# A change to a kernel

A Trainium2 kernel in raw Bass. Each change is traced through the code before it is run; then its result is given, and at the end why.

## The inputs

From the reference program:

~~~python
D_MODEL = 1024
BATCH = 1
SEQ = 512
DEPTH = 2
DEC_BATCH = 8
DEC_SEQ = 8
PAST_LEN = 4096
PAGE_SIZE = 128
EXPAND = 2
D_MIX = EXPAND * D_MODEL
HEAD_DIM = 64
H_A = D_MIX // (2 * HEAD_DIM)
H_B = D_MIX // (2 * HEAD_DIM)
H_KV_B = 2
R_B = H_B // H_KV_B
A_PATTERNS = ((128, 1), (512, 4), (2048, 16))
A_WINDOW = 2048
CMP_BLOCK = 32
CMP_HIDDEN = 128
SLC_BLOCK = 64
SLC_TOPN = 16
SLC_QBLOCK = 64
WIN_B = 512
WIN_QBLOCK = 128
C_DK = 128
C_DV = 128
H_C = D_MIX // C_DK
C_CHUNK = 64
N_EVEN = (DEPTH + 1) // 2
N_ODD = DEPTH // 2
ALPHA = (2 * DEPTH) ** 0.25
BETA = (8 * DEPTH) ** -0.25
SCALE = HEAD_DIM ** -0.5
LN_EPS = 1e-5
RMS_EPS = 1e-6
NEG = -1e30
FORCE = 1e4
AB_SIZES = (H_A * HEAD_DIM,) * 4 + (H_B * HEAD_DIM,) + (H_KV_B * HEAD_DIM,) * 6 + (H_B * HEAD_DIM, 3 * H_B)
AB_COLS = sum(AB_SIZES)
AB_OFFSETS = tuple(int(o) for o in np.cumsum(AB_SIZES)[:-1])
AB_VALUE_SLOTS = (2, 6, 8, 10)
kernel_name = 'hybrid_dilated_nsa_hgrn2_step'
~~~

The reference program's inputs, by name, type and shape:

~~~text
x_prompt: float32 [1, 512, 1024]
x_sample: float32 [8, 8, 1024]
cache_a_k: float32 [1, 8, 2048, 16, 64]
cache_a_v: float32 [1, 8, 2048, 16, 64]
cache_b_cmp_k: float32 [1, 320, 128, 2, 64]
cache_b_cmp_v: float32 [1, 320, 128, 2, 64]
cache_b_slc_k: float32 [1, 320, 128, 2, 64]
cache_b_slc_v: float32 [1, 320, 128, 2, 64]
cache_b_win_k: float32 [1, 8, 512, 2, 64]
cache_b_win_v: float32 [1, 8, 512, 2, 64]
state_c: float32 [1, 8, 16, 128, 128]
page_table: int32 [8, 32]
w_in_ab: float32 [1, 1024, 6960]
w_out_ab: float32 [1, 2048, 1024]
cmp_pe_k: float32 [1, 32, 64]
cmp_w1_k: float32 [1, 2048, 128]
cmp_w2_k: float32 [1, 128, 64]
cmp_pe_v: float32 [1, 32, 64]
cmp_w1_v: float32 [1, 2048, 128]
cmp_w2_v: float32 [1, 128, 64]
w_in_c: float32 [1, 1024, 8192]
c_norm_g: float32 [1, 2048]
w_out_c: float32 [1, 2048, 1024]
lb_param: float32 [2, 2048]
ln_g: float32 [2, 1024]
ln_b: float32 [2, 1024]
~~~

## The kernel

This version passes the check below. Parts that the changes do not touch are left out, as marked.

~~~python
from contextlib import ExitStack
import numpy as np
import concourse.bass as bass
from concourse import mybir
ALU = mybir.AluOpType
ACT = mybir.ActivationFunctionType
AX_X = mybir.AxisListType.X
F32 = mybir.dt.float32
I32 = mybir.dt.int32
U32 = mybir.dt.uint32
P = 128
D_MODEL = 1024
KD = D_MODEL // P
SEQ = 512
NB = 8
NT = 8
TS = NB * NT
TOK = SEQ + TS
# ... lines 19 to 22 left out
KVB = 2
RB = HB // KVB
# ... lines 25 to 28 left out
CB = 32
# ... lines 30 to 43 left out
KC, VC, KS, VS, KW, VW = 5120, 5248, 5376, 5504, 5632, 5760
# ... lines 45 to 52 left out
class Space:
# ... lines 54 to 67 left out
    def sb(self, name, shape, dt=F32):
        return self.stack.enter_context(self.nc.sbuf_tensor(f"{self.tag}_{name}", shape, dt))
    def bank(self, name, shape=(P, 512)):
        return self.stack.enter_context(self.nc.psum_tensor(f"{self.tag}_{name}", list(shape), F32))
# ... lines 72 to 74 left out
    def pool_dma_sem(self, name):
        return Space.kept.enter_context(self.nc.semaphore(f"{self.tag}_{name}"))
def turn_tokens(nc, rows, xT, ident, ident_in, page_loads, page_rows, ahead):
    with Space(nc, "t0") as s:
        x = s.sb("x", [P, TILES + 1, D_MODEL])
        turned = [s.bank(f"turned{b}", (P, 4, P)) for b in range(4)]
        x_ready = [s.sem(f"x_ready{m}") for m in range(TILES + 1)]
        turn_done, copied, ident_ready, pages_ready = (s.sem(n) for n in ("turn_done", "copied", "ident_ready", "pages_ready"))
        with nc.Block() as block:
# ... lines 84 to 108 left out
            def _(dve):
# ... lines 110 to 116 left out
                idx, pages, per, rest = page_rows
# ... lines 118 to 126 left out
    kind, c0, n, which, i = unit
# ... lines 128 to 133 left out
def project_ab(nc, xT, main, main_in, w_in, z, qT, gT, kv, kv_b, sgl, cmp_weights, pe_bias, pTc, vd, zs, ident, d, moved):
    NU, HALF = len(AB_UNITS), SEQ // 2
# ... lines 136 to 149 left out
        kind, c0, n, which, i = AB_UNITS[u]
# ... lines 151 to 167 left out
    with Space(nc, "pab") as s:
# ... lines 169 to 176 left out
        w2 = s.sb("second", [CHID, 3, HD])
# ... lines 178 to 184 left out
        turned, blocks_read, hid_done, h_ready, hid_read, m_done, kc_ready, vc_ready = (
            s.sem(n) for n in ("turned", "blocks_read", "hid_done", "h_ready", "hid_read", "m_done", "kc_ready", "vc_ready"))
# ... lines 187 to 195 left out
        with nc.Block() as block:
# ... lines 197 to 213 left out
            def _(pe):
# ... lines 215 to 257 left out
                def turn_weights():
                    pe.wait_ge(p_ready, 1)
                    for g in range(KVB):
                        for m in range(TILES):
                            last = nc.tensor.transpose(bC[g][:, m * P:(m + 1) * P],
                                                       sc[:, m, g * HG:(g + 1) * HG, :].rearrange("p h n -> p (h n)"), ident[:, :])
                        last.then_inc(t_done, 1)
# ... lines 265 to 292 left out
                def product(u, i, left, right, bank, first):
                    n = width(u)
                    if AB_UNITS[u][0] in "qg":
                        for k in range(4):
                            last = nc.tensor.matmul(bank[:, 0:HALF], left[:, k, 0:n], right[:, k, :], start=(first and k == 0), stop=(k == 3),
                                                    skip_group_check=True)
# ... lines 299 to 523 left out
    def rows_stored(engine):
# ... lines 525 to 543 left out
    def vector(self, dve, line, m, n, x, acc, half_done=None):
        nc = self.nc
        for half in range(2):
# ... lines 547 to 562 left out
def attend_prompt(nc, qT, gT, kv, kv_b, sgl, pTc, vd, ident, bias_p, out, n_moved, move_rows, all_moved, early, early_rows, ahead):
    UNITS = [("A", p, p) for p in range(8)] + [(kind, r, 8 + r) for r in range(RB) for kind in "SW"]
    NU, NJ = len(UNITS), TILES * len(UNITS)
    KEYS_OF = {u for u, (kind, p, grp) in enumerate(UNITS) if kind == "A" or p == 0}
    LAG, RING, TURNED, BEHIND = 3, 4, 4, 5
    ORDER = (1, 3, 0, 2)
    with Space(nc, "ap") as s:
# ... lines 570 to 573 left out
        pT = [s.sb(f"pT{u}", [P, 2 * SEQ]) for u in range(TURNED)]
        nmax, den, rden = (s.sb(n, [P, RING, 2]) for n in ("nmax", "den", "rden"))
        bS = [[s.bank(f"bS{u}{h}") for h in range(2)] for u in range(2)]
        bT = [s.bank(f"bT{h}") for h in range(2)]
        bO = [s.bank(f"bO{u}") for u in range(2)]
        bias_in = [s.sem(f"bias_in{u}") for u in range(2)]
        t_done, t_read = ([s.sem(f"{n}{h}") for h in range(2)] for n in ("t_done", "t_read"))
        s_done, s_read, exp_done, den_ready, p_ready, key_ready, pv_done, o_read = (
# ... lines 582 to 604 left out
        with nc.Block() as block:
# ... lines 606 to 625 left out
            def _(pe):
# ... lines 627 to 663 left out
                def weigh(i):
                    u, m, cols = job(i)
                    kind, p, grp = UNITS[u]
                    pe.wait_ge(t_read[0], place[i] + 1)
                    pe.wait_ge(t_read[1], i + 1)
                    out = bO[grp % 2]
                    if i % TILES == 0:
                        if kind != "W" and grp >= 2:
                            pe.wait_ge(o_read, grp - 1)
                        if kind == "S":
                            for h in range(2):
                                nc.tensor.matmul(out[HD * h:HD * h + HD, :], vd[:, h, p, :], pTc[h][:, :], start=True, stop=False)
                    for j in range(m + 1):
                        for h in range(2):
                            if kind == "A":
                                own = kv[1][:, j, p * P + HD * h:p * P + HD * h + HD]
                            else:
                                c = {"S": VS - KC, "W": VW - KC}[kind] + HD * h
                                own = kv_b[:, j, c:c + HD]
                            last = nc.tensor.matmul(out[HD * h:HD * h + HD, m * P:(m + 1) * P], own, pT[i % TURNED][:, h * cols + j * P:h * cols + (j + 1) * P],
                                                    start=(kind == "A" and j == 0), stop=(j == m and (kind == "A" or kind == "W" and i % TILES == TILES - 1)))
                    last.then_inc(pv_done, 1)
# ... lines 686 to 721 left out
            def _(dve):
                for i in STEPS:
                    if 0 <= i < NJ:
# ... lines 725 to 728 left out
                        for h in range(2):
# ... lines 730 to 733 left out
                            nc.vector.tensor_tensor_reduce(out=sc[i % RING][h][:, 0:cols], in0=bS[i % 2][h][:, 0:cols],
                                                           in1=bias[grp % 2][:, h, SEQ - cols:SEQ], scale=-1.0, scalar=3e38,
                                                           op0=ALU.add, op1=ALU.min,
                                                           accum_out=nmax[:, i % RING, h:h + 1]).then_inc(s_read, 1)
# ... lines 738 to 742 left out
                    if 0 <= i - LAG < NJ:
# ... lines 744 to 748 left out
                        nc.vector.tensor_copy(half_of(j, 1), bT[1][:, 0:cols].rearrange("p (b q) -> p b q", q=HD)).then_inc(t_read[1], 1)
                    if 0 <= i - BEHIND - 1 < NJ and (i - BEHIND - 1) % TILES == TILES - 1:
                        u = (i - BEHIND - 1) // TILES
                        kind, p, grp = UNITS[u]
                        if kind != "S":
                            dve.wait_ge(pv_done, TILES * u + TILES)
                            g = gT[0 if kind == "A" else 1][:, p, :]
                            nc.vector.tensor_tensor(g, bO[grp % 2][:, :], g, ALU.mult).then_inc(o_read, 1)
                dve.wait_ge(o_read, 16)
            @block.gpsimd
            def _(pool):
                for i in range(NJ):
# ... lines 761 to 763 left out
                    for h in range(2):
# ... lines 765 to 767 left out
                        nc.gpsimd.tensor_scalar(at, at, rden[:, i % RING, h:h + 1], gate, ALU.mult, ALU.mult).then_inc(p_ready, 1)
# ... lines 769 to 774 left out
        sp.wait_ge(stored, 16 * 16)
    return out_stored
def merge_ahead(h, w_rows, ahead):
# ... lines 778 to 784 stand in the diff
        w_rest, hT_rest = s.sb("w", [P, 8 - MERGE_W, D_MODEL]), s.sb("hT", [P, 16 - MERGE_H, SEQ])
        w = ([ahead[:, k * D_MODEL:(k + 1) * D_MODEL] for k in range(MERGE_W)] + [w_rest[:, k, :] for k in range(8 - MERGE_W)]
             + [a[:, k * D_MODEL:(k + 1) * D_MODEL] for a in arena[1:] for k in range(4)])
        hT = [ahead[:, MERGE_W * D_MODEL + k * SEQ:MERGE_W * D_MODEL + (k + 1) * SEQ] if k < MERGE_H else hT_rest[:, k - MERGE_H, :] for k in range(16)]
        ins, gl = s.sb("ins", [n, 6, D_MODEL]), s.sb("gl", [n, 3, HB])
# ... lines 790 to 796 stand in the diff
            s.sem(x) for x in ("in_ready", "x_ready", "sig_ready", "ha_ready", "hb_ready", "pool_line", "dve_line"))
        turn_done, turn_copied, y_done, ys_done, y2_ready, normed, ahead_free = (
            s.sem(x) for x in ("turn_done", "turn_copied", "y_done", "ys_done", "y2_ready", "normed", "ahead_free"))
        w_rows = w_out.rearrange("e r c -> (e r) c")
        ORDER = (0, 1, TILES, 2, 3)
        with nc.Block() as block:
            @block.sync
            def _(sp):
# ... lines 805 to 819 left out
                sp.dma_start(x1[:, 0:TILES, :], x_prompt.rearrange("(m p) c -> p m c", p=P)).then_inc(x_ready, 16)
                sp.dma_start(x1[0:n, TILES, :], x_sample).then_inc(x_ready, 16)
# ... lines 822 to 824 left out
                def keep_rows(i):
                    m = ORDER[i]
                    sp.wait_ge(normed, i + 1)
                    sp.dma_start(kept_rows[m], x1[:, m, :]).then_inc(kept_in[m // 2], 16)
# ... lines 829 to 861 left out
            def _(pool):
                pool.wait_ge(sig_ready, 2)
                Line(pool, pool_line)(nc.gpsimd.tensor_tensor(sig[:, 0, :], sig[:, 0, :], ins[:, 0, :], ALU.mult))
                nc.gpsimd.tensor_tensor(ins[:, 2, :], ins[:, 2, :], sig[:, 0, :], ALU.mult).then_inc(ha_ready, 1)
            @block.vector
            def _(dve):
# ... lines 868 to 875 left out
                nc.vector.tensor_tensor(ins[:, 1, :].rearrange("p (r g d) -> p g r d", g=KVB, d=HD),
                                        ins[:, 3, :].rearrange("p (g r d) -> p g r d", g=KVB, d=HD),
                                        sig[:, 1, :].rearrange("p (g r d) -> p g r d", g=KVB, d=HD), ALU.mult).then_inc(hb_ready, 1)
                dve.wait_ge(norm.gain_ready, 32)
                dve.wait_ge(x_ready, 32)
                for i, m in enumerate(ORDER):
# ... lines 882 to 887 left out
                    norm.vector(dve, line, i, k, x1[:, m, :], acc[m % 2] if m < TILES else (acc_s, y2), half_done)
                    nc.vector.tensor_tensor(x1[0:k, m, :], norm.r[0:k, :], norm.bias[0:k, :], ALU.add).then_inc(normed, 1)
                    dve.wait_ge(normed, i + 1)
            @block.tensor
            def _(pe):
                def place(f):
                    if f >= 3:
                        pe.wait_ge(turn_copied, f - 2)
# ... lines 896 to 903 stand in the diff
                        last.then_inc(ahead_free, 1)
                def turn(i):
                    m = ORDER[i]
# ... lines 907 to 914 left out
                pe.wait_ge(ahead_in, 16 * (MERGE_W + MERGE_H))
                for k in range(16):
                    if k >= MERGE_H:
                        pe.wait_ge(w_in[k], 16 * ((0 if k < MERGE_W else 1 if k < 8 else 2) + 1))
# ... lines 919 to 956 left out
def attend_and_compress(nc, z, cache_k, cache_v, o, on, ident, consts, arena, late, ring_in, new_in_ring,
                        pools, idx, weights, pe_bias, w1_first, w1_first_in, x_first, x_first_in, kc, vc, qd, kT_new_b, loads, next_rows, first, first_in, h_stored):
    NP, NF, NK, RING, BEHIND = HA // 2, 5, 10, 6, 8
    KEYS = NK * P + NT
    QUAD = 4 * NT
    NU, QUARTERS, EACH = 2 * NB, 4, CB // 4
# ... lines 963 to 978 left out
    fills = [("Q",)]
# ... lines 980 to 990 left out
    number = {f: n for n, f in enumerate(fills)}
# ... lines 992 to 996 left out
    with Space(nc, "sa") as s_:
# ... lines 998 to 1002 left out
        kT_new = s_.sb("kT_new", [P, NP, TS])
# ... lines 1004 to 1006 left out
        pT, pT_new = s_.sb("pT", [P, NK, P]), s_.sb("pT_new", [NT, P])
# ... lines 1008 to 1013 left out
        x = [x_first, s_.sb("x1", [P, CB, P])]
        bT = [[s_.bank(f"bT{w}{half}") for half in range(2)] for w in range(2)]
        bS, bO = s_.bank("bS"), s_.bank("bO")
        bH = [s_.bank(f"bH{g}") for g in range(KVB)]
        slot_in = ring_in + [s_.sem("slot_in5")]
        turned, copied = ([s_.sem(f"{n}{u}") for u in range(2)] for n in ("turned", "copied"))
# ... lines 1020 to 1022 left out
        new_in, bias_ready, zeroed, scored, s_read, max_ready, exp_done = (
            s_.sem(n) for n in ("new_in", "bias_ready", "zeroed", "scored", "s_read", "max_ready", "exp_done"))
        den_ready, weighed, o_read, wide_ready, on_ready = (s_.sem(n) for n in ("den_ready", "weighed", "o_read", "wide_ready", "on_ready"))
# ... lines 1026 to 1029 left out
        with nc.Block() as block:
# ... lines 1031 to 1098 left out
            def _(pe):
# ... lines 1100 to 1133 left out
                def turn_weights(b, i):
                    pair = pair_of("W", b, i)
                    if i == 0:
                        pe.wait_ge(exp_done, b + 1)
                    tiles = range(8 * i, min(8 * i + 8, NK))
                    for t in tiles:
                        for half in range(2):
                            r = slice(HD * half, HD * half + HD)
                            last = nc.tensor.transpose(pair[half][:, t % 8 * HD:(t % 8 + 1) * HD], sc[b % 2][r, t * P:(t + 1) * P], ident[r, r])
                            if i == 0 and t == 7:
                                last.then_inc(turned[half], 1)
                    if i == 1:
                        for half in range(2):
                            r = slice(HD * half, HD * half + HD)
                            nc.tensor.transpose(pair[half][0:NT, 2 * HD:3 * HD], sc[b % 2][r, NK * P:KEYS], ident[r, r]).then_inc(turned[half], 1)
                def weigh(n):
                    b, f = divmod(n, NF)
                    if f == 0:
                        both(pe, copied, number["W", b, 1] + 1)
                        pe.wait_ge(new_in, 16 * b + 16)
                        if b >= 1:
                            pe.wait_ge(o_read, b)
                        for c in range(4):
                            rows, cols = slice(QUAD * c, QUAD * (c + 1)), slice(4 * HD * c, 4 * HD * (c + 1))
                            nc.tensor.matmul(bO[rows, 0:4 * HD], pT_new[:, rows], v_new[:, cols], start=True, stop=False)
                    at = place["V", n]
                    pe.wait_ge(slot_in[at % RING], 16 * (at // RING) + 16)
                    for t in range(2):
                        for c in range(4):
                            rows, cols = slice(QUAD * c, QUAD * (c + 1)), slice(4 * HD * c, 4 * HD * (c + 1))
                            last = nc.tensor.matmul(bO[rows, 0:4 * HD], pT[:, 2 * f + t, rows], ring[at % RING][:, t, cols],
                                                    start=False, stop=(f == NF - 1 and t == 1))
                    last.then_inc(weighed, 1)
# ... lines 1167 to 1325 left out
            def _(dve):
# ... lines 1327 to 1354 left out
                for s in range(STEPS):
# ... lines 1356 to 1359 left out
                    if s == 0:
                        nc.vector.memset(qd[:, :, :, :, :], 0.0).then_inc(zeroed, 1)
# ... lines 1362 to 1369 left out
                    if f == 0 and 1 <= b <= NB:
                        add_bias(b - 1, 2)
                        dve.wait_ge(s_read, 3 * b)
# ... lines 1373 to 1386 left out
                    if s == 3:
                        n = number["B",]
                        dve.wait_ge(turned[1], n + 1)
                        nc.vector.tensor_copy(kT_new_b[:, :, :].rearrange("p j t -> p (j t)"), bT[n % 2][1][:, 0:2 * TS]).then_inc(copied[1], 1)
                copy_result(dve, nc.vector.tensor_copy, 1, NU - 1)
    def out_stored(sp):
# ... lines 1393 to 1399 stand in the diff
    halves = ((slice(0, HD), slice(HD, P)), (slice(HD, P), slice(0, HD)))
    pool_rows = [p.rearrange("e n (s c) g d -> (e n s) (c g d)", c=CB) for p in pools]
    wk, wv = (c.rearrange("e b (p c) g d -> (e b) p c (g d)", c=4) for c in (win_k, win_v))
    with Space(nc, "sb") as s:
        xk, xv = ([x, y] for x, y in zip(first, second))
# ... lines 1405 to 1408 left out
        sc_w, pc = s.sb("sc_w", [P, 4 * P + NT]), s.sb("pc", [P, P])
        pT = [s.sb(f"pT{u}", [P, KVB, EACH, HD]) for u in range(2)]
# ... lines 1411 to 1413 left out
        base, slope_c, slope_x, bias_new, bias_w, group = consts
        score, score2, top, carrier = s.sb("score", [P, NSEL]), s.sb("score2", [P, NSEL]), s.sb("top", [P, 8]), s.sb("carrier", [1, 4])
        drop = s.sb("drop", [P, NSEL - 1, 2])
        ad, ad_x = s.sb("ad", [P, P]), s.sb("ad_x", [P, P])
        low, low_w, nmax, cmax = s.sb("low", [P, 9]), s.sb("low_w", [P, 2]), s.sb("nmax", [P, 3]), s.sb("cmax", [P, 1])
        low2, low_x, den2, den_x = s.sb("low2", [P, 2]), s.sb("low_x", [P, 1]), s.sb("den2", [P, 2]), s.sb("den_x", [P, 1])
# ... lines 1420 to 1427 stand in the diff
        lower_copied, scored, s_read, weighed, o_done, o_read = (
            s.sem(n) for n in ("lower_copied", "scored", "s_read", "weighed", "o_done", "o_read"))
        c_done, cmax_ready, c_exp, pc_ready, g_done, sel_read, ad_ready, bd_ready = (
            s.sem(n) for n in ("c_done", "cmax_ready", "c_exp", "pc_ready", "g_done", "sel_read", "ad_ready", "bd_ready"))
        max_ready, exp_done, line_sem = (s.sem(n) for n in ("max_ready", "exp_done", "line"))
        fills = []
        for b in range(-1, NB + 1):
            mine, before, after = 0 <= b < NB, b >= 1, b + 1 < NB
            for kind, j in (("K", 0), ("K", 1), ("P", 0), ("K", 2), ("P", 1), ("K", 3), ("Pc", 0), ("P", 2), ("W", 0), ("P", 3), ("Pw", 0)):
                if kind in "KW" and mine:
                    fills.append((kind, b, j))
                if kind in ("P", "Pw") and before:
                    fills.append((kind, b - 1, j))
# ... lines 1441 to 1447 stand in the diff
            engine.wait_ge(upper_copied[upper[n]], sum(e == upper[n] for e in upper[:n + 1]))
        def wait_turns(engine, *fill):
            for half in range(2):
                engine.wait_ge(turned[half], number[fill] + 1)
        def score_no(b, j):
            return len(SCORES) * b + SCORES.index(j)
        with nc.Block() as block:
# ... lines 1455 to 1479 left out
            def _(pool):
                def gather(b, x, rows, ready):
                    pool.indirect_dma_start(x[b % 2][:, :, :].rearrange("p c k -> p (c k)"), None, rows,
                                            bass.IndirectOffsetOnAxis(ap=idx[:, b:b + 1], axis=0)).then_inc(ready[b % 2], 16)
# ... lines 1484 to 1486 left out
                def distances(b):
                    pool.wait_ge(ad_ready, b + 1)
                    for j in range(TC):
                        if b >= 1:
                            pool.wait_ge(s_read, score_no(b - 1, j) + 1)
# ... lines 1492 to 1504 left out
            def _(pe):
# ... lines 1506 to 1543 left out
                def scores_of_two(b, j):
                    n = score_no(b, j)
                    if n >= 1:
                        pe.wait_ge(s_read, n)
                    wait_copies(pe, number["K", b, j // 2])
# ... lines 1549 to 1554 left out
                def turn_weights(b, j):
                    pe.wait_ge(exp_done, 5 * b + j + 1)
                    turn(("P", b, j), [sc[b % 2][:, NT + (EACH * j + t) * P:NT + (EACH * j + t + 1) * P] for t in range(EACH)])
                def turn_window(b):
                    pe.wait_ge(exp_done, 5 * b + 5)
                    turn(("Pw", b, 0), [sc_w[:, t * P:(t + 1) * P] for t in range(4)], (False, True))
                    bank = bT[number["Pw", b, 0] % 2][0]
                    nc.tensor.transpose(bank[0:NT, 2 * P:3 * P], sc[b % 2][:, 0:NT], ident[:, :])
                    nc.tensor.transpose(bank[0:NT, 3 * P:4 * P], sc_w[:, 4 * P:4 * P + NT], ident[:, :]).then_inc(turned[0], 1)
                def weigh(b, j):
                    if j == 0:
                        pe.wait_ge(xv_in[b % 2], 16 * (b // 2) + 16)
                        if b >= 1:
                            pe.wait_ge(o_read, b)
                    wait_copies(pe, number["P", b, j])
                    for t in range(EACH):
                        for g in range(KVB):
                            r = slice(HD * g, HD * g + HD)
                            last = nc.tensor.matmul(bO[r, HD:2 * HD], pT[j % 2][:, g ^ (t // 4), t, :], xv[b % 2][:, EACH * j + t, r],
                                                    start=(j == 0 and t == 0), stop=False)
                    last.then_inc(weighed, 1)
                def weigh_rest(b):
                    wait_copies(pe, number["Pc", b, 0])
                    wait_copies(pe, number["Pw", b, 0])
                    for g in range(KVB):
                        r = slice(HD * g, HD * g + HD)
                        nc.tensor.matmul(bO[r, HD:2 * HD], pT_n[:, 0, r], v_new[b % 2][:, 0, r], start=False, stop=True)
                    for t in range(4):
                        for g in range(KVB):
                            r = slice(HD * g, HD * g + HD)
                            nc.tensor.matmul(bO[r, 2 * HD:3 * HD], pT_w[:, g, t, :], xwv[b % 2][:, t, r], start=(t == 0), stop=False)
                    for g in range(KVB):
                        r = slice(HD * g, HD * g + HD)
                        nc.tensor.matmul(bO[r, 2 * HD:3 * HD], pT_n[:, 1, r], v_new[b % 2][:, 1, r], start=False, stop=True)
                    for g in range(KVB):
# ... lines 1590 to 1595 stand in the diff
                    if after:
                        blocks(b + 1)
                    if mine:
# ... lines 1599 to 1604 stand in the diff
                        keys(b, 2)
                        scores_of_two(b, 2)
                    if after:
                        groups(b + 1)
                    if before:
                        weigh(b - 1, 0)
                        turn_weights(b - 1, 1)
# ... lines 1612 to 1634 left out
            def _(act):
                def lower_keys(b, j):
# ... lines 1637 to 1640 left out
                    nc.scalar.copy(kT[:, 1024 * j:1024 * (j + 1)].rearrange("p (t n) -> p t n", n=P)[:, :, 0:HD],
                                   bT[n % 2][0][:, :].rearrange("p (t n) -> p t n", n=HD)).then_inc(lower_copied, 1)
                def lower_window(b):
                    n = number["W", b, 0]
# ... lines 1645 to 1647 left out
                    nc.scalar.copy(kT_w[:, :].rearrange("p (t n) -> p t n", n=P)[:, :, 0:HD],
                                   bT[n % 2][0][:, 0:4 * HD].rearrange("p (t n) -> p t n", n=HD)).then_inc(lower_copied, 1)
                def copy_weights(b, j):
# ... lines 1651 to 1657 stand in the diff
                    n = number["Pc", b, 0]
                    for half, done in ((0, lower_copied), (1, upper_copied[0])):
                        act.wait_ge(turned[half], n + 1)
                        nc.scalar.copy(pT_c[b % 3][:, HD * half:HD * half + HD], bT[n % 2][half][:, 0:HD]).then_inc(done, 1)
                def copy_window(b):
                    n = number["Pw", b, 0]
# ... lines 1664 to 1666 left out
                    nc.scalar.copy(pT_w[:, 1, :, :].rearrange("p t q -> p (t q)"), bT[n % 2][1][:, 0:4 * HD]).then_inc(upper_copied[0], 1)
                    act.wait_ge(turned[0], n + 1)
                    nc.scalar.copy(pT_w[:, 0, :, :].rearrange("p t q -> p (t q)"), bT[n % 2][0][:, 0:4 * HD])
                    nc.scalar.copy(pT_n[:, :, :].rearrange("p j c -> p (j c)"), bT[n % 2][0][0:NT, 2 * P:4 * P]).then_inc(lower_copied, 1)
# ... lines 1671 to 1676 left out
                for b in range(-1, NB + 1):
# ... lines 1678 to 1687 left out
                    if after:
                        act.wait_ge(cmax_ready, b + 2)
                        nc.scalar.activation(pc[:, :], bM[:, 0:P], ACT.Exp, bias=cmax[:, :], accum_out=cden[:, 0:1]).then_inc(c_exp, 1)
# ... lines 1691 to 1712 left out
            def _(dve):
# ... lines 1714 to 1716 left out
                dve.wait_ge(const_ready, 16 * 6)
# ... lines 1718 to 1720 left out
                def upper_keys(b, j):
# ... lines 1722 to 1725 left out
                    nc.vector.tensor_copy(kT[:, 1024 * j:1024 * (j + 1)].rearrange("p (t n) -> p t n", n=P)[:, :, HD:P],
                                          bT[n % 2][1][:, :].rearrange("p (t n) -> p t n", n=HD)).then_inc(upper_copied[1], 1)
                def upper_window(b):
                    n = number["W", b, 0]
# ... lines 1730 to 1732 left out
                    nc.vector.tensor_copy(kT_w[:, :].rearrange("p (t n) -> p t n", n=P)[:, :, HD:P],
                                          bT[n % 2][1][:, 0:4 * HD].rearrange("p (t n) -> p t n", n=HD)).then_inc(upper_copied[1], 1)
                def block_max(b):
                    dve.wait_ge(c_done, b + 1)
                    nc.vector.tensor_reduce(cmax[:, :], bM[:, 0:P], AX_X, ALU.max, negate=True).then_inc(cmax_ready, 1)
# ... lines 1738 to 1744 stand in the diff
                    dve.wait_ge(g_done, b + 1)
                    nc.vector.tensor_reduce(score[:, 1:NSEL - 2], bM[:, P + 2:2 * P - 2].rearrange("p (j e) -> p j e", e=2),
                                            AX_X, ALU.add).then_inc(sel_read, 1)
# ... lines 1748 to 1752 left out
                    line(nc.vector.tensor_scalar(drop[:, :, :], score2[:, 0:NSEL - 1].unsqueeze(2).broadcast_to([P, NSEL - 1, 2]),
# ... lines 1754 to 1760 left out
                def add_bias(b, j):
# ... lines 1762 to 1771 left out
                    if j == "w":
                        add(sc_w[:, 0:4 * P], bank[:, :], bias_w[:, 0:4 * P], low_w[:, 0:1]).then_inc(s_read, 1)
                    elif j == "n":
                        add(sc[b % 2][:, 0:NT], bank[:, 0:NT], bias_new[:, :], low[:, 8:9])
                        add(sc_w[:, 4 * P:], bank[:, NT:2 * NT], bias_w[:, 4 * P:], low_w[:, 1:2]).then_inc(s_read, 1)
                    else:
# ... lines 1778 to 1783 stand in the diff
                    line(nc.vector.tensor_reduce(den_x[:, :], den8[:, b % 2, 1:8:2], AX_X, ALU.add))
                    for to, of in halves:
                        last = nc.vector.tensor_copy(den2[to, 1:2], den_x[of, :])
# ... lines 1787 to 1792 left out
                    nc.vector.tensor_tensor(ob[b % 2][:, :, :], bO[:, 0:3 * HD].rearrange("p (j d) -> p j d", d=HD),
                                            rden[:, :].unsqueeze(2).broadcast_to([P, 3, HD]), ALU.mult).then_inc(o_read, 1)
                for b in range(-1, NB + 1):
# ... lines 1796 to 1811 left out
                    if mine:
# ... lines 1813 to 1818 left out
                        dve.wait_ge(s_read, len(SCORES) * (b + 1))
# ... lines 1820 to 1825 left out
                            last = nc.vector.tensor_copy(low2[to, 1:2], low_x[of, :])
                        line(last)
                        line(nc.vector.tensor_reduce(nmax[:, 0:1], low2[:, :], AX_X, ALU.min))
# ... lines 1829 to 1834 stand in the diff
        for u in range(2):
            sp.wait_ge(stored[u], 48 * (NB // 2))
    return out_stored
def first_head(w_in, ahead):
    wv = w_in.rearrange("e (k p) (s c) -> p (e k) s c", p=P, s=4)
    to = ahead[:, :].rearrange("p (s k c) -> p s k c", s=4, k=KD)
    return [(to[:, at], wv[:, :, c, 0:P]) for c, at in enumerate((1, 2, 0, 3))]
def recurrence(nc, xT, w_in, consts, const_ready, state0, state_p, state_s, oT, ident, moves, arena, ahead_in, next_weights, next_rows, next_in, bR, spare, spare_free):
# ... lines 1843 to 1846 left out
    with Space(nc, "rec") as s:
# ... lines 1848 to 1876 left out
        bS, bA, bU, bO, bX = (s.bank(n) for n in ("bS", "bA", "bU", "bO", "bX"))
# ... lines 1878 to 1895 left out
        turned, own_turned, pairs_done = (s.sem(n) for n in ("turned", "own_turned", "pairs_done"))
# ... lines 1897 to 1905 left out
        with nc.Block() as block:
# ... lines 1907 to 1943 left out
            def _(pe):
# ... lines 1945 to 1958 left out
                def product(left, right, bank, first, beside=None):
                    for k in range(4):
                        last = nc.tensor.matmul(bank[:, 0:SEQ // 2], left[:, k, :], right[:, k, :], start=(first and k == 0), stop=(k == 3),
                                                skip_group_check=True)
# ... lines 1963 to 2434 left out
def project_out(nc, oT, w_out, x1, kept_rows, ln_g, ln_b, y_rows, ahead, begun, all_stored):
    AHEAD = len(ahead)
    n = TS
    with Space(nc, "out") as s:
# ... lines 2439 to 2441 left out
        acc = [begun[0:2], [begun[2], s.bank("acc11")]]
# ... lines 2443 to 2531 left out
def build(nc, d):
    with ExitStack() as top:
        Space.kept, Space.last = top, None
        def keep(stack, name, shape, dt=F32):
            return stack.enter_context(nc.sbuf_tensor(name, shape, dt))
        def sem(name):
            return top.enter_context(nc.semaphore(name))
        arena = [keep(top, f"arena{i}", [P, 4 * D_MODEL]) for i in range(3)]
        ahead = arena[0]
        ident = keep(top, "ident", [P, P])
        pe_bias = [keep(top, f"pe_bias{u}", [P, 1]) for u in range(2)]
        idx, pages = (keep(top, n, [P, NB], I32) for n in ("page_idx", "pages"))
# ... lines 2544 to 2551 left out
        with ExitStack() as until_merge:
            late = keep(until_merge, "late", [P, 8 * D_MODEL])
            first = [late[:, 4 * D_MODEL * u:4 * D_MODEL * (u + 1)].rearrange("p (c k) -> p c k", c=CB) for u in range(2)]
            with ExitStack() as s:
# ... lines 2556 to 2577 left out
                def gather_late(pool):
                    pool.indirect_dma_start(x_first[:, :, :].rearrange("p c k -> p (c k)"), None, d["cache_b_cmp_k"].rearrange("e n (s c) g d -> (e n s) (c g d)", c=CB),
                                            bass.IndirectOffsetOnAxis(ap=idx[:, 0:1], axis=0)).then_inc(x_first_in, 16)
                def load_keys(sp):
                    all_published(sp)
                    z_stored(sp)
                    kc, kl = cache_parts(d["cache_a_k"])
                    slots = [a[:, 2 * D_MODEL * i:2 * D_MODEL * (i + 1)] for a in arena for i in range(2)]
                    for i, c in enumerate((QA, KA)):
                        sp.dma_start(slots[5][0:TS, i * D_MODEL:(i + 1) * D_MODEL], d["z"][SEQ:TOK, c:c + D_MODEL]).then_inc(new_in_ring, 16)
                    for f in range(4):
                        sp.dma_start(slots[f].rearrange("p (r c) -> p r c", r=2), kc[0, :, 2 * f:2 * f + 2, :]).then_inc(ring_in[f], 16)
# ... lines 2590 to 2592 left out
            merge_in, rec_in, rec_const_ready = (sem(n) for n in ("merge_ahead_in", "rec_w0_in", "rec_const_ready"))
            out_in = [sem(f"out_ahead_in{i}") for i in range(3)]
            with ExitStack() as s:
# ... lines 2596 to 2598 left out
                kc, vc = (keep(s, n, [P, NB, P]) for n in ("kc", "vc"))
                first, first_in, sb_const_ready = first[::-1], [sem(f"first_{n}_in") for n in "kv"], sem("sb_const_ready")
                qd, kT_new = keep(s, "qd", [P, NB, KVB, RB, NT]), keep(s, "kT_new", [P, 2, TS])
                sb_consts = [(keep(s, f"sb_{n}", [P, d[n].shape[1]]), d[n]) for n in ("slc_base", "slc_slope", "slc_slope_x", "slc_new", "bias_win_s", "group_sum")]
                a_stored = attend_and_compress(nc, d["z"], d["cache_a_k"], d["cache_a_v"], d["oA"], on, ident, d, arena, late, ring_in, new_in_ring,
                                               cmp_rows, idx, cmp_weights, pe_bias, w1_first, w1_first_in, x_first, x_first_in, kc, vc, qd, kT_new,
                                               [(to[:, :], what, sb_const_ready) for to, what in sb_consts], slc_rows, first, first_in, h_stored)
                arena, ahead = arena[::-1], arena[2]
                def load_merge(sp):
# ... lines 2608 to 2615 stand in the diff
        x1 = keep(top, "x1", [P, TILES + 1, D_MODEL])
        x1T = keep(top, "x1T", [P, KD, TOK])
        x1_kept = [sem(f"x1_kept{u}") for u in range(2)]
        def rows_stored(sp):
            a_stored(sp)
            b_stored(sp)
        def load_consts(sp):
            for to, what in rec_consts:
                sp.dma_start(to[:, :], what).then_inc(rec_const_ready, 16)
            sp.dma_start(lbp[:, :, :], d["lb_param"].rearrange("l (h p) -> p l h", p=P), allow_slow_non_contiguous=True).then_inc(rec_const_ready, 16)
            sp.dma_start(gain[:, :], d["c_norm_g"].rearrange("e (h p) -> p (e h)", p=P), allow_slow_non_contiguous=True).then_inc(rec_const_ready, 16)
        def load_head(sp):
            for to, what in first_head(d["w_in_c"], ahead):
                sp.dma_start(to, what).then_inc(rec_in, 16)
        out_home = keep(top, "w_out_rows", [P, 3 * D_MODEL])
        out_rows = [a[:, k * D_MODEL:(k + 1) * D_MODEL] for a, n in ((arena[0], 4), (out_home, 3), (arena[1], 4)) for k in range(n)]
        def load_out(sp, first, n, arrived):
# ... lines 2633 to 2639 stand in the diff
                                d["state_c"].rearrange("e b h k v -> (e b) h k v"),
                                d["out18"].rearrange("e b h k v -> (e b h) k v"), d["out19"].rearrange("e b h k v -> (e b) h k v"),
                                oT, ident, old_rows(d), arena, rec_in,
                                [lambda sp: load_out(sp, 4, 3, out_in[1]), lambda sp: load_out(sp, 0, 4, out_in[0]), lambda sp: load_out(sp, 7, 4, out_in[2])], out_rows, out_in, three, [x1[:, m, :] for m in range(TILES)], x1_kept)
        yp = d["out0"].rearrange("b (m p) c -> (b m) p c", p=P)
        project_out(nc, oT, d["w_out_c"], x1, d["x1"], d["ln_g"], d["ln_b"],
                    [yp[m] for m in range(TILES)] + [d["out1"].rearrange("b t c -> (b t) c")], out_rows, three, rec_stored)
        Space.last.sem_stack.close()
# ... lines 2648 to 2705 left out
~~~

## The check

Each version is built for the chip and then run in the instruction-level simulator with its race detector on. The run must end, and the outputs must be finite and agree with the reference within bounds. A version can fail by a data race, a semaphore race, a deadlock, NaN or inf, wrong values, a read of memory that it has not written, or a refusal by the build. The simulator fills memory that was never written with NaN and refuses most reads of bytes that still belong to an earlier tile.

## Change 1, to the kernel above

~~~diff
--- before.py
+++ after.py
@@ -778,7 +778,17 @@
     return ([(ahead[:, k * D_MODEL:(k + 1) * D_MODEL], w_rows[k * P:(k + 1) * P, :]) for k in range(MERGE_W)]
             + [(ahead[:, MERGE_W * D_MODEL + k * SEQ:MERGE_W * D_MODEL + (k + 1) * SEQ], h[k]) for k in range(MERGE_H)])
 MERGE_W, MERGE_H = 3, 2
-def merge(nc, h, z, o_a, o_cmp, o_slc, o_win, x_prompt, x_sample, w_out, ln_g, ln_b, x1, x1T, ident, arena, ahead_in, rows_stored, loads, next_weights, kept_rows, kept_in):
+MERGE_BEGUN = ((0, 0, 0), (0, 0, 1), (0, 1, 0), (0, 1, 1), (1, 0, 0), (1, 0, 1))
+def merge_begin(nc, ahead, ahead_in, begun):
+    def begin(pe, n):
+        m, half, k = MERGE_BEGUN[n]
+        if n == 0:
+            pe.wait_ge(ahead_in, 16 * (MERGE_W + MERGE_H))
+        at = MERGE_W * D_MODEL + k * SEQ + m * P
+        nc.tensor.matmul(begun[2 * m + half][:, :], ahead[:, at:at + P], ahead[:, k * D_MODEL + 512 * half:k * D_MODEL + 512 * half + 512],
+                         start=(k == 0), stop=False, skip_group_check=True)
+    return begin
+def merge(nc, h, z, o_a, o_cmp, o_slc, o_win, x_prompt, x_sample, w_out, ln_g, ln_b, x1, x1T, ident, arena, ahead_in, rows_stored, loads, next_weights, kept_rows, kept_in, begun):
     n, rows = TS, slice(SEQ, TOK)
     with Space(nc, "mab") as s:
         ahead = arena[0]
@@ -790,7 +800,7 @@
         sig, sgl = s.sb("sig", [n, 2, D_MODEL]), s.sb("sgl", [n, 3, HB])
         hs, y2 = s.sb("hs", [P, 16, n]), s.sb("y2", [n, 512])
         norm = Norm(nc, s, ln_g, ln_b, 0)
-        acc = [[s.bank(f"acc{u}{b}") for b in range(2)] for u in range(2)]
+        acc = [begun[0:2], [begun[2], s.bank("acc11")]]
         acc_s, turned = s.bank("acc_s"), [s.bank(f"turned{b}", (P, 4, P)) for b in range(3)]
         w_in = [s.sem(f"w_in{k}") for k in range(16)]
         in_ready, x_ready, sig_ready, ha_ready, hb_ready, pool_line, dve_line = (
@@ -896,8 +906,10 @@
                     return turned[f % 3]
                 def project(m, k, halves=(0, 1)):
                     for half in halves:
+                        if (m, half, k) in MERGE_BEGUN:
+                            continue
                         last = nc.tensor.matmul(acc[m % 2][half][:, :], hT[k][:, m * P:(m + 1) * P],
-                                                w[k][:, 512 * half:512 * half + 512], start=(k == 0), stop=(k == 15))
+                                                w[k][:, 512 * half:512 * half + 512], start=(k == 0), stop=(k == 15), skip_group_check=True)
                         if k == 15:
                             last.then_inc(y_done, 1)
                     if m == TILES - 1 and halves == (1,) and k == max(MERGE_W, MERGE_H) - 1:
@@ -1393,7 +1405,7 @@
         for u in range(2):
             sp.wait_ge(stored[u], 16 * (NB // 2))
     return out_stored
-def attend_sample_b(nc, z, pools, idx, win_k, win_v, first, first_in, second, kc, vc, qd, kT_new, consts, const_ready, o_cmp, o_slc, o_win, ident, ahead):
+def attend_sample_b(nc, z, pools, idx, win_k, win_v, first, first_in, second, kc, vc, qd, kT_new, consts, const_ready, o_cmp, o_slc, o_win, ident, ahead, begun, begin):
     NKT, TC, GONE = CB, 8, -2e4
     QUARTERS, EACH = 4, CB // 4
     NOLD = NKT * P
@@ -1420,8 +1432,7 @@
         den8, den, rden, cden = s.sb("den8", [P, 2, 8]), s.sb("den", [P, 2, 3]), s.sb("rden", [P, 3]), s.sb("cden", [P, 2])
         ob = [s.sb(f"ob{u}", [P, 3, HD]) for u in range(2)]
         bT = [[s.bank(f"bT{u}{half}") for half in range(2)] for u in range(2)]
-        bS = [s.bank(f"bS{u}") for u in range(2)]
-        bM, bO = s.bank("bM"), s.bank("bO")
+        bM, bS, bO = begun[0], begun[1:3], s.bank("bO")
         w_in, turned, upper_copied = ([s.sem(f"{n}{u}") for u in range(2)] for n in ("w_in", "turned", "upper_copied"))
         stored = [s.pool_dma_sem(f"stored{u}") for u in range(2)]
         xk_in, xv_in = ([sem, s.pool_dma_sem(n)] for sem, n in zip(first_in, ("xk1_in", "xv1_in")))
@@ -1441,7 +1452,7 @@
                 if kind == "Pc" and after:
                     fills.append((kind, b + 1, j))
         number = {f: n for n, f in enumerate(fills)}
-        upper = [int(f[0] in "KW") for f in fills]
+        upper = [int(f[0] in "KW" or f[:2] == ("P", NB - 1)) for f in fills]
         SCORES = (0, 1, 2, 3, 4, 5, 6, 7, "w", "n")
         def wait_copies(engine, n):
             engine.wait_ge(lower_copied, n + 1)
@@ -1590,6 +1601,23 @@
                         r = slice(HD * g, HD * g + HD)
                         last = nc.tensor.matmul(bO[r, 0:HD], pT_c[b % 3][:, r], vc[:, b, r], start=True, stop=True)
                     last.then_inc(o_done, 1)
+                def finish_last():
+                    turn_weights(NB - 1, 0)
+                    begin(pe, 0)
+                    turn_weights(NB - 1, 1)
+                    begin(pe, 1)
+                    weigh(NB - 1, 0)
+                    turn_weights(NB - 1, 2)
+                    pe.wait_ge(s_read, len(SCORES) * NB)
+                    begin(pe, 2)
+                    weigh(NB - 1, 1)
+                    turn_weights(NB - 1, 3)
+                    weigh(NB - 1, 2)
+                    turn_window(NB - 1)
+                    weigh(NB - 1, 3)
+                    weigh_rest(NB - 1)
+                    for n in range(3, len(MERGE_BEGUN)):
+                        begin(pe, n)
                 pe.wait_ge(const_ready, 16 * 6)
                 for b in range(-1, NB + 1):
                     mine, before, after = 0 <= b < NB, b >= 1, b + 1 < NB
@@ -1599,6 +1627,9 @@
                         keys(b, 0)
                         keys(b, 1)
                         scores_of_two(b, 0)
+                    if b == NB:
+                        finish_last()
+                        continue
                     if before:
                         turn_weights(b - 1, 0)
                     if mine:
@@ -1651,7 +1682,7 @@
                     n = number["P", b, j]
                     if QUARTERS * b + j >= 2:
                         act.wait_ge(weighed, QUARTERS * b + j - 1)
-                    for half, done in ((0, lower_copied), (1, upper_copied[0])):
+                    for half, done in ((0, lower_copied), (1, upper_copied[0]))[0:1 if b == NB - 1 else 2]:
                         act.wait_ge(turned[half], n + 1)
                         nc.scalar.copy(pT[j % 2][:, half, :, :].rearrange("p t q -> p (t q)"), bT[n % 2][half][:, :]).then_inc(done, 1)
                 def copy_blocks(b):
@@ -1738,7 +1769,7 @@
                 def block_weights(b):
                     dve.wait_ge(c_exp, b + 1)
                     line(nc.vector.reciprocal(cden[:, 1:2], cden[:, 0:1]))
-                    line(nc.vector.tensor_scalar(pc[:, :], pc[:, :], cden[:, 1:2], None, ALU.mult))
+                    line(nc.vector.tensor_tensor(pc[:, :], pc[:, :], cden[:, 1:2].broadcast_to([P, P]), ALU.mult))
                     nc.vector.scalar_tensor_tensor(out=pc[:, :], in0=pc[:, :], scalar=TINY, in1=pc[:, :],
                                                    op0=ALU.is_ge, op1=ALU.mult).then_inc(pc_ready, 1)
                 def select(b):
@@ -1778,6 +1809,11 @@
                         dve.wait_ge(bd_ready, TC * b + j + 1)
                         add(sc[b % 2][:, NT + 512 * j:NT + 512 * (j + 1)], bank[:, :], bd[:, 4 * j:4 * j + 4, :].rearrange("p c n -> p (c n)"),
                             low[:, j:j + 1]).then_inc(s_read, 1)
+                def upper_weights(b, j):
+                    n = number["P", b, j]
+                    dve.wait_ge(weighed, QUARTERS * b + j - 1)
+                    dve.wait_ge(turned[1], n + 1)
+                    nc.vector.tensor_copy(pT[j % 2][:, 1, :, :].rearrange("p t q -> p (t q)"), bT[n % 2][1][:, :]).then_inc(upper_copied[1], 1)
                 def outputs(b):
                     dve.wait_ge(exp_done, 5 * b + 5)
                     nc.vector.tensor_reduce(den2[:, 0:1], den8[:, b % 2, 0:8:2], AX_X, ALU.add)
@@ -1829,6 +1865,9 @@
                         for to, of in halves:
                             last = nc.vector.tensor_copy(nmax[to, 2:3], nmax[of, 0:1])
                         last.then_inc(max_ready, 1)
+                    if b == NB:
+                        for j in range(QUARTERS):
+                            upper_weights(b - 1, j)
                     if before:
                         outputs(b - 1)
     def out_stored(sp):
@@ -2608,8 +2647,10 @@
                     h_stored(sp)
                     for to, what in merge_ahead(d["h"], w_out_ab, ahead):
                         sp.dma_start(to, what).then_inc(merge_in, 16)
+                begun_banks = ExitStack()
+                begun = [begun_banks.enter_context(nc.psum_tensor(f"begun{i}", [P, 512], F32)) for i in range(3)]
                 b_stored = attend_sample_b(nc, d["z"], slc_rows, idx, d["cache_b_win_k"], d["cache_b_win_v"], first, first_in, x_slc, kc, vc, qd, kT_new,
-                                           [to for to, what in sb_consts], sb_const_ready, d["ocmp"], d["oslc"], d["owin"], ident, load_merge)
+                                           [to for to, what in sb_consts], sb_const_ready, d["ocmp"], d["oslc"], d["owin"], ident, load_merge, begun, merge_begin(nc, ahead, merge_in, begun))
         rec_consts = [(keep(top, "scan_on", [P, TOK]), d["scan_on"]), (keep(top, "pair_all", [P, SEQ], I32), d["pair_all"]),
                       (keep(top, "pair_own", [TS, TS], I32), d["pair_own"][0:TS, 0:TS]), (keep(top, "row_own", [TS, NB // 2]), d["row_own"])]
         lbp, gain = keep(top, "lbp", [P, 2, HC]), keep(top, "norm_gain", [P, HC])
@@ -2633,7 +2674,8 @@
             for k in range(first, first + n):
                 sp.dma_start(out_rows[k], d["w_out_c"].rearrange("e r c -> (e r) c")[k * P:(k + 1) * P, :]).then_inc(arrived, 16)
         merge(nc, d["h"], d["z"], d["oA"], d["ocmp"], d["oslc"], d["owin"], xp2, xs2, d["w_out_ab"], d["ln_g"], d["ln_b"], x1, x1T, ident,
-              arena, merge_in, rows_stored, load_consts, load_head, d["x1"], x1_kept)
+              arena, merge_in, rows_stored, load_consts, load_head, d["x1"], x1_kept, begun)
+        begun_banks.close()
         oT = keep(top, "oT", [P, HC, TOK])
         three = [top.enter_context(nc.psum_tensor(f"three{i}", [P, 512], F32)) for i in range(3)]
         rec_stored = recurrence(nc, x1T, d["w_in_c"], [to for to, what in rec_consts] + [lbp, gain], rec_const_ready,
~~~

### Trace

1. Hunks in order.
 - `merge_begin` is new: six matmuls into `begun[2*m+half]`, reading `ahead`, waiting `ahead_in` at 16*5 = 80. `merge` takes `begun`.
 - `acc` becomes `[begun[0:2], [begun[2], acc11]]`.
 - `project` skips the begun triples and sets `skip_group_check`.
 - `attend_sample_b` takes `begun, begin`; `bM, bS` become `begun[0], begun[1:3]`.
 - `upper` is 1 also for `("P", NB-1, *)`.
 - `finish_last` replaces iteration b = NB on the PE by `continue`.
 - `copy_weights` for b = NB-1 copies half 0 only; DVE `upper_weights` copies half 1.
 - `block_weights` uses `tensor_tensor` with a broadcast operand.
 - `build` opens `begun_banks` and closes it after `merge`.

2. Bank count. `attend_sample_b`: 4 `bT` + 3 begun + `bO` = 8. `merge`: 3 begun + `acc11` + `acc_s` + 3 `turned` = 8. The Trainium skill gives 8 banks on its PSUM page. `begun_banks.close()` stands before the three `three{i}` banks; `recurrence` then names five more, again 8. The begun banks are opened before Space "sb" and closed after "mab", so lifetimes nest. Shapes [P, 512] F32 equal the default of `bank`.

3. Operands of `begin`. Lhs: `at = 3072 + k*512 + m*128`, 128 columns. In `merge`, `hT[k]` for k < 2 is `ahead[:, 3072 + k*512 : ...]`, sliced `m*P:(m+1)*P`: the same bytes. Rhs: `k*1024 + 512*half`, equal to `w[k][:, 512*half:...]`, as k = 0, 1 < MERGE_W. Banks: (0,0)→0, (0,1)→1, (1,0)→2, matching `acc[0][0]`, `acc[0][1]`, `acc[1][0]`. Is `ahead` the same arena? `arena, ahead = arena[::-1], arena[2]` evaluates the right side first, so `ahead` is old arena[2], which is the new `arena[0]`, and `merge` sets `ahead = arena[0]`. `load_merge` writes `merge_ahead(..., ahead)` with 5 DMAs of 16 on `merge_in`; the wait of 80 is the full sum.

4. Could that wait hang? The PE blocks at `begin(pe, 0)` until `load_merge` has run on its queue. Where `ahead` is called lies in lines left out (1455 to 1479). The stores drained by `out_stored` use pool-made semaphores `stored{u}`, and nothing printed makes `load_merge` wait on the PE's last steps; its visible wait is `h_stored`. Not closed by a printed line, but no cycle is shown.

5. Accumulation. `begin` 0 has start=True on begun[0], which clears that bank's bits in all quadrants (128 output partitions), then overwrites; `begin` 1 adds k = 1. In `merge`, `project(0,0)` and `project(0,1)` skip both halves; `project(0,2)` has start False and adds. For m = 1, half 0 skips k = 0, 1, while half 1 on `acc11` runs from k = 0 with start. For m = 2, `start=(k == 0)` restarts begun[0], and (2,0,0) is not in the tuple. Does a foreign matmul hit these banks between? After `finish_last` the PE loop ends, and `merge` puts transposes on `turned` and samples on `acc_s`. The bits persist, as the PSUM page says. `last` unbound when both halves skip? It is used only inside the loop after the `continue`, or at `m == TILES - 1` = 3, which is never skipped.

6. Readers of bM before `begin` 0. They are `block_max`, the ACT Exp, and the `sel_read` reduction of `score`; the last are for block 7, in iteration b = 6 where `after` holds. `finish_last` calls `turn_weights(7, 0)` first, waiting `exp_done` at 36. That exp needs the maximum of block 7, which the DVE publishes through `max_ready` in iteration 7, after block 7's `score` was consumed through `line(...)` steps; the ACT Exp on bM was waited through `c_exp`. So begun[0] is free by transitive waits. PE's later `groups`/`blocks` do not run at b = 8.

7. Readers of bS before `begin` 2. `pe.wait_ge(s_read, len(SCORES)*NB)` = 80. `s_read` rises once per score; score "n" does two adds, and only the second carries the increment, on the same queue after the first. The last score number is 79, so 80 covers both bS banks. `begin` 2 and 3 use begun[1], 4 and 5 begun[2], all after this wait.

8. `upper` counts. Fills at b = 8 are P(7,0), P(7,1), P(7,2), P(7,3), Pw(7,0). All K and W fills stand earlier, so `upper_copied[1]` is incremented by the DVE for keys and window, then four times in j order: the same order as the list. Pc and Pw stay 0, incremented by ACT; the P(7,*) increments vanish from `upper_copied[0]` and from its sums together. `lower_copied` still rises once per fill. Each `upper_copied` semaphore keeps one incrementing engine, so no wait is met by the wrong increment.

9. `upper_weights`: `weighed` at 4*7 + j - 1. j = 0: 27, meaning `weigh(6,2)`, the last reader of pT[0]. j = 1: 28 = `weigh(6,3)`. j = 2: 29 = `weigh(7,0)`. j = 3: 30 = `weigh(7,1)`. Right slot each time. It waits `turned[1]` at n+1, the fill's transposes. ACT writes `pT[.., 0]` and DVE `pT[.., 1]`: disjoint bytes, and bT halves are separate banks, so no collision. Operands are PSUM to SBUF fp32 on VectorE, legal.

10. Cycle test of the tail. PE: turn 0, begin 0, turn 1, begin 1, weigh 0 (copies 0), turn 2, wait 80, weigh 1, turn 3, weigh 2, window, weigh 3, rest. DVE upper 0 and 1 need turns 0 and 1, issued before weigh 0 and weigh 1. Upper 2 needs turn 2 and weigh 0, both before weigh 2. Upper 3 needs turn 3 and weigh 1, both before weigh 3. ACT's half 0 has the same conditions. Turn 1 ahead of weigh 0 uses the other bT pair, since fill numbers are consecutive. The wait of 80 is met by DVE adds of iteration 7, before `upper_weights`. `outputs(7)` follows the four copies, and its `o_done` comes from `weigh_rest`, which the PE reaches. No cycle.

11. Does `continue` lose work? At b = 8 only `before` parts applied; turns, weighs, window and rest for block 7 are all in `finish_last`. The tail of the old loop is partly left out; no other `before` call is printed. `turn` counts keep fill order.

12. `block_weights`: `cden[:, 1:2].broadcast_to([P, P])` is a step-0 read of a value just written, ordered by `line(...)` around the reciprocal. Two SBUF inputs, both from partition 0, so no quadrant mismatch as VectorE's page warns. The product is the same.

13. Release of `ahead`. PE's early reads precede `ahead_free`, incremented by a later PE matmul at m = 3; matmuls complete in program order by the TensorE page. `load_head` therefore stays ordered after them.

14. Weighing. No fault is found in the printed lines. The riskiest access is `begin(pe, 0)` writing begun[0] while it still serves as bM; it closes on `pe.wait_ge(exp_done, 5 * b + j + 1)` in `turn_weights(7, 0)`, backed by `s_read` at 80 for bS. The residual risk is the unseen place of `load_merge` on its queue and the unseen `turn`. The forecast is a pass.

Verdict before the run: it passes the check (chance of passing: 84 in 100).

### Result

The version passed the check. It also gave the right result on a Trainium2 chip.

## Why change 1 passed

A near version failed with a semaphore race:

~~~text
SemaphoreRace: Activation (I-17307) increments semaphore 202:sb_upper_copied0 from 47 to 48 and is not ordered after PE (I-16826)'s wait for it >= 47, which can be met by DVE (I-18238) (incremented it to 47) and also by this update: on hardware the wait may pass after either.
~~~

From that version to this one:

~~~diff
--- before.py
+++ after.py
@@ -1453,5 +1453,5 @@
                     fills.append((kind, b + 1, j))
         number = {f: n for n, f in enumerate(fills)}
-        upper = [int(f[0] in "KW") for f in fills]
+        upper = [int(f[0] in "KW" or f[:2] == ("P", NB - 1)) for f in fills]
         SCORES = (0, 1, 2, 3, 4, 5, 6, 7, "w", "n")
         def wait_copies(engine, n):
@@ -1814,5 +1814,5 @@
                     dve.wait_ge(weighed, QUARTERS * b + j - 1)
                     dve.wait_ge(turned[1], n + 1)
-                    nc.vector.tensor_copy(pT[j % 2][:, 1, :, :].rearrange("p t q -> p (t q)"), bT[n % 2][1][:, :]).then_inc(upper_copied[0], 1)
+                    nc.vector.tensor_copy(pT[j % 2][:, 1, :, :].rearrange("p t q -> p (t q)"), bT[n % 2][1][:, :]).then_inc(upper_copied[1], 1)
                 def outputs(b):
                     dve.wait_ge(exp_done, 5 * b + 5)
~~~

The place most easily broken is the split of the last block's weight copies. ACT's `copy_weights` now does half 0 only for `b == NB - 1`, and VectorE's `upper_weights` does half 1. Two queues could then raise one semaphore.

The line that holds is `upper = [int(f[0] in "KW" or f[:2] == ("P", NB - 1)) for f in fills]`, with `.then_inc(upper_copied[1], 1)`. `upper_copied[1]` is raised by VectorE alone (32 K, 8 W, 4 P: 44), and `upper_copied[0]` by ACT alone (28 P, 8 Pc, 8 Pw: 44). `wait_copies` counts over the same list.

In the near version the four P increments stayed on `upper_copied[0]`: 32 P + 8 Pc + 8 Pw = 48. By count, P(7,3) is 47 (VectorE, I-18238) and Pw(7) is 48 (ACT, I-17307). `finish_last` issues `turn_window(NB - 1)` before `weigh(NB - 1, 3)`, so ACT's window copy may finish before VectorE's copy of P(7,3). PE's wait for 47 could then pass on ACT's increment, with half of `pT` still old.

The deciding rule, from the message: an increment that a wait did not count must be ordered after that wait, or after the increments that the wait counted. Before the change ACT alone raised `upper_copied[0]`, in queue order.

The trace in hindsight. The forecast was right. Step 8 decided it: it recounts the fills of iteration 8 and finds that each `upper_copied` semaphore keeps one incrementing engine, which is exactly what the near version lacked. Step 9's `weighed` values recount as 27, 28, 29 and 30. Step 10's order agrees with `finish_last`.

Step 4 left the issue place of `load_merge` open, and step 11 rested on the left-out tail of the PE loop. Step 6 relied on left-out calls for the order of `block_max`, `select` and the maximum. The pass shows that no deadlock or race came of these in the simulator, and the chip run gave the right result.

To carry over. When part of a copy moves to another engine, recount every semaphore it raised, and check that an increment from the other engine cannot meet a wait meant for the moved one.
